# A change to a kernel

A Trainium2 kernel in raw Bass. Each change is traced through the code before it is run; then its result is given, and at the end why.

## The inputs

From the reference program:

~~~python
D_MODEL = 1024
BATCH = 1
SEQ = 256
DEPTH = 2
DEC_BATCH = 1
DEC_SEQ = 512
PAST_LEN = 128
N_MIXERS = 2
D_FF = 2816
FFN_RESIDUAL_WEIGHT = 0.5
CONV_WIDTH = 31
CONV_HALF = CONV_WIDTH // 2
N_HEADS = 8
QK_NOPE_DIM = 128
QK_ROPE_DIM = 64
V_HEAD_DIM = 128
Q_LORA_RANK = 384
KV_LORA_RANK = 256
ROPE_THETA = 10000.0
Q_BLOCK = 128
NORM_EPS = 1e-6
kernel_name = 'hybrid_conformer_mla_encoder'
_drawn_inputs = setup_inputs
def setup_inputs(seed: int = 0) -> dict:
    key = jax.random.key(seed)
    ks = iter(jax.random.split(key, 64))
    def w(shape, fan_in):
        return jax.random.normal(next(ks), shape, jnp.float32) * fan_in ** -0.5
    def g(n):
        return 1.0 + 0.01 * jax.random.normal(next(ks), (n,), jnp.float32)
    def b(n):
        return 0.01 * jax.random.normal(next(ks), (n,), jnp.float32)
    p = {}
    p['x_prompt'] = jax.random.normal(next(ks), (BATCH, SEQ, D_MODEL), jnp.float32)
    p['x_sample'] = jax.random.normal(next(ks), (DEC_BATCH, DEC_SEQ, D_MODEL), jnp.float32)
    def add_ffn(prefix):
        p[prefix + '_pre_g'] = g(D_MODEL)
        p[prefix + '_w_gate'] = w((D_MODEL, D_FF), D_MODEL)
        p[prefix + '_w_up'] = w((D_MODEL, D_FF), D_MODEL)
        p[prefix + '_w_down'] = w((D_FF, D_MODEL), D_FF)
        p[prefix + '_post_g'] = g(D_MODEL)
    add_ffn('l0_ffn1')
    p['l0_mix_pre_g'] = g(D_MODEL)
    p['l0_conv_w_pw1'] = w((D_MODEL, 2 * D_MODEL), D_MODEL)
    p['l0_conv_b_pw1'] = b(2 * D_MODEL)
    p['l0_conv_w_dw'] = w((CONV_WIDTH, D_MODEL), CONV_WIDTH)
    p['l0_conv_b_dw'] = b(D_MODEL)
    p['l0_conv_ln_g'] = g(D_MODEL)
    p['l0_conv_ln_b'] = b(D_MODEL)
    p['l0_conv_w_pw2'] = w((D_MODEL, D_MODEL), D_MODEL)
    p['l0_conv_b_pw2'] = b(D_MODEL)
    p['l0_mix_post_g'] = g(D_MODEL)
    add_ffn('l0_ffn2')
    add_ffn('l1_ffn1')
    p['l1_mix_pre_g'] = g(D_MODEL)
    p['l1_mla_w_dq'] = w((D_MODEL, Q_LORA_RANK), D_MODEL)
    p['l1_mla_q_norm_g'] = g(Q_LORA_RANK)
    p['l1_mla_w_uq'] = w((Q_LORA_RANK, N_HEADS * (QK_NOPE_DIM + QK_ROPE_DIM)), Q_LORA_RANK)
    p['l1_mla_w_dkv'] = w((D_MODEL, KV_LORA_RANK + QK_ROPE_DIM), D_MODEL)
    p['l1_mla_kv_norm_g'] = g(KV_LORA_RANK)
    p['l1_mla_w_uk'] = w((KV_LORA_RANK, N_HEADS * QK_NOPE_DIM), KV_LORA_RANK)
    p['l1_mla_w_uv'] = w((KV_LORA_RANK, N_HEADS * V_HEAD_DIM), KV_LORA_RANK)
    p['l1_mla_w_o'] = w((N_HEADS * V_HEAD_DIM, D_MODEL), N_HEADS * V_HEAD_DIM)
    p['l1_mix_post_g'] = g(D_MODEL)
    add_ffn('l1_ffn2')
    return p
def setup_inputs(seed=0):
    import zlib
    import numpy as np
    out = dict(_drawn_inputs(seed))
    spreads = {}
    factors = {'l0_ffn1_pre_g': 7.749,
     'l0_ffn1_post_g': 8.0,
     'l0_mix_pre_g': 7.321,
     'l0_conv_b_pw1': 4.33,
     'l0_conv_ln_g': 5.233,
     'l0_conv_ln_b': 4.063,
     'l0_mix_post_g': 7.168,
     'l0_ffn2_pre_g': 8.0,
     'l0_ffn2_post_g': 8.0,
     'l1_ffn1_pre_g': 8.0,
     'l1_ffn1_post_g': 8.0,
     'l1_mix_pre_g': 8.0,
     'l1_mla_q_norm_g': 8.0,
     'l1_mla_kv_norm_g': 8.0,
     'l1_mix_post_g': 64.0,
     'l1_ffn2_pre_g': 64.0,
     'l1_ffn2_post_g': 64.0,
     'l0_conv_b_dw': 4.219,
     'l0_conv_b_pw2': 3.575}
    for name, (base, spread) in spreads.items():
        noise = np.random.default_rng([zlib.crc32(name.encode()), seed]).standard_normal(out[name].shape)
        drawn = base * np.exp(spread * noise) if base else spread * noise
        out[name] = __import__('jax').numpy.asarray(drawn.astype(out[name].dtype))
    for name, factor in factors.items():
        out[name] = (out[name] * factor).astype(out[name].dtype)
    return out
~~~

## The kernel

This version passes the check below. Parts that the changes do not touch are left out, as marked.

~~~python
from contextlib import ExitStack
from itertools import count
import concourse.bass as bass
from concourse import mybir
F32 = mybir.dt.float32
F32R = mybir.dt.float32r
I32 = mybir.dt.int32
ALU = mybir.AluOpType
ACT = mybir.ActivationFunctionType
AX_X = mybir.AxisListType.X
P = 128
D_MODEL = 1024
KT = D_MODEL // P
D_FF = 2816
PROMPT, SAMPLE = 256, 512
TOK = PROMPT + SAMPLE
TILES = TOK // P
HALF = TOK // 2
WIDE = 512
EPS = 1e-6
SUBS = ("ffn", "conv", "ffn", "ffn", "mla", "ffn")
# ... lines 22 to 41 left out
PHASES = 4
# ... lines 43 to 46 left out
OUT_N = FAR + SAMPLE // PHASES
IN_N = OUT_N + STEPS - 1
NEAR, PHASE_TOK = PROMPT // PHASES, TOK // PHASES
GROUPS = PHASES * len(SPREAD_CHUNKS)
LATE = 6
HEADS = 8
NOPE, ROPE, VDIM = 128, 64, 128
Q_RANK, KV_RANK = 384, 256
QT, KVT = Q_RANK // P, KV_RANK // P
LAT = QT + KVT + 1
KV_COLS = KV_RANK + ROPE
PAIRS = HEADS // 2
# ... lines 59 to 64 stand in the diff
    return ROOT_GAIN / factor / float(count) ** 0.5
def root_eps(factor=1.0):
    return EPS * (ROOT_GAIN / factor) ** 2
def factor(b):
    return 0.5 if SUBS[b] == "ffn" else 1.0
# ... lines 70 to 72 left out
QN_UNIT, KV_UNIT = (3, 9, 11, 13), (8, 10, 12, 14)
UNIT0, SLOT, LOADED, UNIT, SUM_NO = [], [], [], {}, {}
def place_units():
    for b, kind in enumerate(SUBS):
        UNIT0.append(len(SLOT))
        free, turn = [list(range(4)), list(range(4, 8))], 0
        def group(names, loaded=4, after=(0, 1, 2, 3)):
            slots = free[turn % 2]
# ... lines 81 to 114 left out
def row_unit(b, c, h=0):
    if SUBS[b] == "ffn":
        return UNIT["row", b, c // 2 * 2, h]
    return UNIT0[b] + (2 * KT if SUBS[b] == "conv" else 15) + c
# ... lines 119 to 124 left out
PRE_ROW, POST_ROW, PW2_ROW, Q_ROW, KV_ROW, ROWS = 0, 6, 12, 13, 14, 15
PRODUCTS7 = (("A11", "B11"), ("S2", "T2"), ("A12", "B21"), ("S3", "T3"), ("S1", "T1"), ("A22", "T4"), ("S4", "B22"))
PAIR_UNIT = {"B11": (0, 0), "B21": (0, 1), "T3": (1, 0), "B22": (1, 1), "T1": (2, 0), "T2": (2, 1), "T4": (3, 0)}
PAIR_BANKS = ((0, 1, 2), (3, 6, 7))
# ... lines 129 to 140 left out
Q_KEYS = [(0, PROMPT) if t < 2 else (PROMPT, SAMPLE) for t in range(TILES)]
# ... lines 142 to 147 left out
        self.lat, self.lat_turn = {}, {}
# ... lines 149 to 156 left out
    def add(self, us, *step):
        self.steps.append(step)
        self.clock += us
    def free(self, unit, *event):
        self.freed[unit] = event
        self.free_at[unit] = self.clock
# ... lines 163 to 179 left out
def plan():
    s = Plan()
    def up(b, c, half, middle=()):
# ... lines 183 to 364 left out
    for b, kind in enumerate(SUBS):
# ... lines 366 to 414 left out
        else:
# ... lines 416 to 450 left out
            for t in range(TILES):
# ... lines 452 to 456 left out
                if t == 1:
                    s.weights(until=UNIT0[b] + KV_UNIT[0])
                if t in (2, 4):
                    s.add(1.6, "proj", 0, (t - 2) // 2)
            s.add(0.45, "rope_turn", 5)
            for i in range(2, 6):
                s.add(1.0, "proj", 0, i)
# ... lines 464 to 469 left out
                n, t, h = next(early)
                down(b, n, t, h, next(placed))
            for n in range(QK + 2):
# ... lines 473 to 486 stand in the diff
                    early_down()
                if n >= 2:
                    s.add(0.4, "probs_turn", n - 2)
                if n >= 5 and n % 2 == 1:
                    s.add(0.6, "value", (n - 5) // 2)
                    if n == 5 + 2 * (3 * (HEADS - 1) - 1):
                        for i in range(4, 7):
                            s.free(UNIT0[b] + i, "attention", 3 * (HEADS - 1))
# ... lines 495 to 497 left out
            s.free(UNIT0[b] + 7, "attention", QK // 2)
            for n, t, h in early:
                down(b, n, t, h, next(placed))
            s.weights(until=row_unit(b, 7))
# ... lines 502 to 505 left out
def trunk(nc, x_in, weights, vectors, rows, rope_in, spread_in, bias_in, ident_in, y_out, x_kept):
    work = plan()
    with ExitStack() as ctx:
        place, spot = [(nc.sbuf_base + 31) // 32 * 32], {}
# ... lines 510 to 516 left out
        def over(name, shape, offset, dt=F32):
            return nc.alloc_sbuf_tensor_at(name, shape, dt, offset=offset)
# ... lines 519 to 528 left out
        g_post = sbuf("g_post", [P, D_MODEL])
        act_out = sbuf("act_out", [P, 2, WIDE])
# ... lines 531 to 533 left out
        rope = sbuf("rope", [P, TILES, 2, ROPE])
# ... lines 535 to 538 left out
        spare = (place[0] + 31) // 32 * 32
        room = nc.sbuf_usable_end - spare
# ... lines 541 to 551 left out
        blank = over("blank", [P, 2 * P], spot["hid"])
        cin = over("cin", [P, CIN_SLOTS, D_MODEL], spot["y"])
        co = over("co", [P, KT, TOK], spot["hid"])
        pacc = over("pacc", [P, 2, CONV_OUT], spare)
        spread_w_at = (spare + 2 * CONV_OUT * 4 + 31) // 32 * 32
        spread_w = over("spread_w", [P, 2, SPREAD * GROUP], spread_w_at)
        spread_at = spread_w_at + 2 * SPREAD * GROUP * 4
        late_spread_w = over("late_spread_w", [P, GROUPS - LATE, SPREAD * GROUP], spot["xn"])
        out_bias = over("out_bias", [P, GROUPS], spread_at)
        phased = [over(f"phased{i}", [P, PHASES, IN_N], spot[n]) for i, n in enumerate(("g_pre", "g_post"))]
        tap_out = [t[:, 0:CONV_OUT] for t in (y[:, 4, :], y[:, 5, :], junk)]
        xh = over("xh", [P, 2, D_MODEL], spare)
        zs = over("zs", [P, 2, KT, P], spare + 2 * D_MODEL * 4)
        lat_tok = over("lat_tok", [P, TILES, Q_RANK + KV_RANK], spare)
        lat = over("lat", [P, 2, LAT, TOK], spot["y"], F32R)
        lat_g = over("lat_g", [P, Q_RANK + KV_RANK], spot["hid"] + 4 * TOK * 4)
        qn = over("qn", [P, 2, 2, TOK], spot["hid"] + 4 * TOK * 4, F32R)
# ... lines 569 to 577 stand in the diff
               over("pt0_lo", [P, KEYS, 2 * P], spot["w_stage"] + 7 * D_MODEL * 4, F32R)],
# ... lines 579 to 585 stand in the diff
        pre_loaded, post_loaded, lat_g_loaded = sem("pre_loaded"), sem("post_loaded"), sem("lat_g_loaded")
        w_loaded = [sem(f"w_loaded{s}") for s in range(RING)]
        w_rounded, w_split = sem("w_rounded"), sem("w_split")
        up_full, act_done, prod_done, h_hi, up_done = (
            sem(n) for n in ("up_full", "act_done", "prod_done", "h_hi", "up_done"))
        out_full, y_done, y_sq, y_gain, x_done, x_sq = (
            sem(n) for n in ("out_full", "y_done", "y_sq", "y_gain", "x_done", "x_sq"))
# ... lines 593 to 612 left out
        proj_full, proj_hi, proj_done = sem("proj_full"), sem("proj_hi"), sem("proj_done")
# ... lines 614 to 616 left out
        pv_full, o_hi, o_done, stored = sem("pv_full"), sem("o_hi"), sem("o_done"), sem("stored")
        def cols(half):
            return slice(half * HALF, (half + 1) * HALF)
        def toks(t):
            return slice(t * P, (t + 1) * P)
# ... lines 622 to 654 left out
        def wait_free(engine, u):
# ... lines 656 to 666 left out
            elif what == "proj":
                engine.wait_ge(proj_full, n)
            else:
                engine.wait_ge(pv_full, n)
        def qr(h, i, rows_, cols_):
            return xn[rows_, i, h + 1, cols_] if h + 1 < HEADS else qr7[i][rows_, cols_]
# ... lines 673 to 679 stand in the diff
            def places(i):
                even = [(xn[0:ROPE, i, 1:8:2, toks(t)], (0, 4))]
                odd = [(xn[ROPE:P, i, 2:7:2, toks(t)], (0, 3)), (qr7[i][ROPE:P, toks(t)].rearrange(
                    "p (a n) -> p a n", a=1), (3, 1))]
# ... lines 684 to 707 left out
        def _(sp):
            def row(to, n, loaded):
                sp.dma_start(to, rows[n:n + 1, :].broadcast_to([P, D_MODEL])).then_inc(loaded, 16)
            def load(u):
                sp.dma_start(w_stage[:, SLOT[u], :], weights[WHERE[u]]).then_inc(w_loaded[SLOT[u]], 16)
            def load_x(t):
                sp.dma_start(x[:, t, :], x_in[toks(t), :]).then_inc(x_loaded[t], 16)
# ... lines 715 to 741 left out
            row(g_pre[:, :], PRE_ROW, pre_loaded)
# ... lines 743 to 754 left out
            row(g_post[:, :], POST_ROW, post_loaded)
            sp.dma_start(vec[:, :], vectors).then_inc(vec_loaded, 16)
            sp.dma_start(rope[:, :, :, :], rope_in).then_inc(rope_loaded, 16)
            load(6)
# ... lines 759 to 771 stand in the diff
                    sp.wait_ge(pair_done, 4 * (CHUNKS - PLAIN) // 2)
                    sp.dma_start(out_bias[:, :], bias_in).then_inc(bias_loaded, 16)
                    load_spread(0)
                    load_spread(1)
                if u == UNIT0[2]:
                    sp.wait_ge(y_done, work.out_start[1] + 2 * TILES)
                    row(g_pre[:, :], PRE_ROW + 2, pre_loaded)
                if u == UNIT0[4] + LATENT_W:
                    sp.wait_ge(out_full, work.out_end[3])
                    sp.dma_start(lat_g[:, 0:Q_RANK], rows[Q_ROW:Q_ROW + 1, 0:Q_RANK].broadcast_to([P, Q_RANK])
                                 ).then_inc(lat_g_loaded, 16)
                    sp.dma_start(lat_g[:, Q_RANK:], rows[KV_ROW:KV_ROW + 1, 0:KV_RANK].broadcast_to([P, KV_RANK])
# ... lines 784 to 789 stand in the diff
                    for r in range(PHASES):
                        send(3, r)
                elif u == row_unit(1, 1):
                    load_spread(2)
                    load_spread(3)
                elif u == row_unit(1, 3):
# ... lines 796 to 800 left out
                elif u == row_unit(1, 7):
# ... lines 802 to 810 left out
            for t in range(TILES - 1):
                sp.wait_ge(x_done, norm_no(5, t) + 1)
                sp.dma_start(y_out[toks(t), :], x[:, t, :]).then_inc(stored, 16)
            for h in range(2):
                sp.wait_ge(x_done, norm_no(5, TILES - 1) + 1 + h)
                sp.dma_start(y_out[toks(TILES - 1), half_row(h)], x[:, TILES - 1, half_row(h)]).then_inc(stored, 16)
            sp.wait_ge(stored, 16 * (TILES + 1))
        @block.gpsimd
        def _(pool):
            done = [0, 0]
            for kind, *at in work.steps:
# ... lines 822 to 825 left out
                if kind == "rope_q" and at[0] < 4:
# ... lines 827 to 829 left out
                    for h in (2 * at[0], 2 * at[0] + 1):
                        other = own_rows(h + 1)
                        for i in range(2):
# ... lines 833 to 835 left out
                            pool.memset(qr(h, i, other, slice(0, TOK)).bitcast(F32), 0.0).then_inc(blanks, 1)
                elif kind == "split":
# ... lines 838 to 845 left out
                    pool.tensor_tensor(w_lo[:, s, 0:n], w_stage[:, s, 0:n], w_hi[:, s, 0:n].bitcast(F32),
                                       ALU.subtract).then_inc(w_split, 1)
                elif kind == "sums":
# ... lines 849 to 853 left out
                    pool.tensor_tensor(t12[:, 0:WIDE], b2[:, 0:WIDE], b1[:, 0:WIDE], ALU.subtract).then_inc(w_sum, 1)
                    pool.wait_ge(w_sum, n + 1)
                    pool.tensor_tensor(t12[:, WIDE:], b2[:, WIDE:], t12[:, 0:WIDE], ALU.subtract).then_inc(w_sum, 1)
                    pool.tensor_tensor(b2[:, 0:WIDE], b2[:, WIDE:], b2[:, 0:WIDE], ALU.subtract).then_inc(w_sum, 1)
                    pool.wait_ge(w_sum, n + 2)
                    pool.tensor_tensor(t4[:, 0:WIDE], b1[:, WIDE:], t12[:, WIDE:], ALU.subtract).then_inc(w_sum, 1)
                elif kind == "gain":
# ... lines 861 to 864 left out
                    if t == 0:
                        pool.wait_ge(post_loaded, 16 * (b + 1))
                    pool.tensor_tensor(y[:, t, :], y[:, t, :], g_post[:, :], ALU.mult).then_inc(y_gain, 1)
# ... lines 868 to 883 left out
                elif kind == "back":
                    t, = at
                    for i in range(2):
                        k = slice(4 * i, 4 * i + 4)
                        pool.wait_ge(ln_hi, 2 * t + i + 1)
                        pool.tensor_tensor(xn[:, 1, k, toks(t)], zs[:, t % 2, k, :], xn[:, 0, k, toks(t)].bitcast(F32),
                                           ALU.subtract).then_inc(ln_done, 1)
        @block.tensor
        def _(pe):
            def mm3(out, a, m, start, stop):
                pe.matmul(out, a[0], m[0], start=start, stop=False)
                pe.matmul(out, a[0], m[1], start=False, stop=False)
                return pe.matmul(out, a[1], m[0], start=False, stop=stop)
# ... lines 897 to 900 left out
            def both(t, k, c):
                return [t[:, i, k, c] for i in range(2)]
            def unit(u, c0, n):
                return [t[:, SLOT[u], c0:c0 + n] for t in (w_hi, w_lo)]
            def flat(s0, s1, c0, n):
                return [t[:, s0:s1, :].rearrange("p a n -> p (a n)")[:, c0:c0 + n] for t in (w_hi, w_lo)]
            def up(b, c, half, part, q):
                bank, u, r = 2 * (q % 2), column_unit(b, c), q - work.up_start[b]
# ... lines 909 to 916 left out
                for k in range(4 * part, 4 * part + 4):
                    for g in range(2):
                        mm = mm3(ps[:, bank + g, 0:HALF], unit(u + g, k * P, P), both(xn, k, cols(half)),
                                 k == 0, k == KT - 1)
                if part == 1:
                    mm.then_inc(up_full, 1)
            def winograd(b, c, g, i, m):
# ... lines 924 to 936 left out
                for k in range(4):
                    mm = mm3(ps[:, PAIR_BANKS[g][i % 3], 0:HALF], unit(u + unit_, column * WIDE + k * P, P),
                             [input_block(a, j, k) for j in range(2)], k == 0, k == 3)
                mm.then_inc(pair_full, 1)
            def down(b, n, t, h, j, d):
                c0, nc_ = blocks(b)[n]
                last = n == len(blocks(b)) - 1
                if SUBS[b] == "ffn":
                    if t == 0:
                        pe.wait_ge(w_split, row_unit(b, c0 + nc_ - 1, h) + 1)
# ... lines 947 to 953 stand in the diff
                    pe.wait_ge(ln_done, 2 * t + n + 1)
                else:
                    pe.wait_ge(o_done, 3 * (c0 + nc_ - 1) + t // 2 + 1)
# ... lines 957 to 965 left out
                for k in range(nc_):
                    if SUBS[b] == "mla" and (t, h) == (0, 0):
                        pe.wait_ge(w_split, row_unit(b, c0 + k) + 1)
                    if SUBS[b] == "ffn" and t in (0, 3) and h == 0:
# ... lines 970 to 973 left out
                    if SUBS[b] == "ffn":
                        src, w = both(hid, k, toks(t)), unit(row_unit(b, c0 + k, h), k % 2 * WIDE, WIDE)
                    else:
                        src, w = both(xn, c0 + k, toks(t)), unit(row_unit(b, c0 + k), h * WIDE, WIDE)
                    mm = mm3(ps[:, out_bank(b, last, j), :], src, w, k == 0, k == nc_ - 1)
                mm.then_inc(out_full, 1)
            def turn(b, t):
                no = norm_no(b, t)
                pe.wait_ge(xn_ready, no + 1)
                for i in range(2):
                    if t in (2, 4) and b > 0:
                        pe.wait_ge(y_done, work.out_end[b - 1] - (2 if t == 2 else 0))
                    elif t in (0, 1) and no > 0:
                        pe.wait_ge(turn_done, 2 * (no - 1) + i + 1)
                    elif t in (3, 5):
                        pe.wait_ge(turn_done, 2 * (no - 2) + i + 1)
                    for k in range(4):
                        mm = pe.transpose(ps[:, turn_bank(t) + i, k * P:(k + 1) * P],
                                          y[:, t, (4 * i + k) * P:(4 * i + k + 1) * P], ident[:, :])
                    mm.then_inc(turn_full, 1)
                if b == 0 and t < 3:
                    keep_busy(0, (5, 3, 2)[t], blank)
            def taps(c, r, g):
# ... lines 997 to 1002 left out
                for m in range(STEPS):
                    mm = pe.matmul(ps[:, 6 + r // 2, r % 2 * 2 * P:r % 2 * 2 * P + OUT_N],
                                   spread_of(g)[:, m * P:(m + 1) * P],
                                   phased[g // PHASES % 2][:, r, m:m + OUT_N], start=m == 0, stop=m == STEPS - 1)
                mm.then_inc(taps_full, 1)
            def stats(t):
# ... lines 1009 to 1015 left out
                for k in range(KT):
# ... lines 1017 to 1021 left out
                    if k in CHAINED_CHUNKS:
                        src = co[:, k, toks(t)] if t < 2 else co[:, k, PROMPT + t - 2:TOK:PHASES]
                    elif t < 2:
                        pe.transpose(out, co[:, k, (2 * t + 1) * PHASE_TOK - NEAR:(2 * t + 1) * PHASE_TOK + NEAR], ident[:, :])
                        out, src = out[0:NEAR, :], co[:, k, 2 * t * PHASE_TOK:2 * t * PHASE_TOK + NEAR]
                    else:
                        src = co[:, k, (t - 2) * PHASE_TOK + NEAR:(t - 1) * PHASE_TOK]
                    mm = pe.transpose(out, src, ident[:, :])
                mm.then_inc(ln_full, 1)
            def back(t):
                base = LN_BANKS[t % 3]
                for i in range(2):
                    pe.wait_ge(ln_xh, 2 * t + i + 1)
                    for k in range(4 * i, 4 * i + 4):
                        mm = pe.transpose(ps[:, base + i, k % 4 * P:(k % 4 + 1) * P],
                                          xh[:, t % 2, k * P:(k + 1) * P], ident[:, :])
                    mm.then_inc(ln_back, 1)
                if t == 0:
                    keep_busy(4, 10)
            def latent(which, t, i):
                pe.wait_ge(turn_done, 2 * norm_no(4, t + 1))
                pe.wait_ge(w_split, UNIT0[4] + (3 if which == "q" else 7))
# ... lines 1044 to 1048 left out
                for k in range(KT):
                    w = flat(0, 3, k * n, n) if which == "q" else flat(4, 8, k * n, n)
                    mm = mm3(ps[:, i % 4, 0:n], both(xn, k, toks(t)), w, k == 0, k == KT - 1)
                mm.then_inc(lat_full, 1)
            def lat_turn(which, t):
                pe.wait_ge(lat_done, work.lat[which, t] + 1)
# ... lines 1055 to 1059 left out
                bank, c0 = lat_bank(which, t), 0 if which == "q" else Q_RANK
                for k in range(3):
                    src = key_tok[t] if c0 + k * P == Q_RANK + KV_RANK else lat_tok[:, t, c0 + k * P:c0 + (k + 1) * P]
                    mm = pe.transpose(ps[:, bank, k * P:(k + 1) * P], src, ident[:, :])
                mm.then_inc(lat_turn_full, 1)
            def rope_q(t):
                pe.wait_ge(lat_turned, work.lat_turn["q", t] + 1)
                pe.wait_ge(w_split, UNIT0[4] + 8)
# ... lines 1068 to 1071 left out
                for k in range(QT):
                    mm = mm3(ps[:, t % 2, :], both(lat, k, toks(t)), flat(4, 8, KT * KV_COLS + k * WIDE, WIDE),
                             k == 0, k == QT - 1)
                mm.then_inc(rq_full, 1)
            def rope_turn(t):
                if t >= 2:
                    pe.wait_ge(qr_done, t - 1)
                keep_busy(6 + t % 2, {0: 9, 5: 12}.get(t, 0))
                pe.wait_ge(rq_done, t + 1)
                for p in range(PAIRS):
                    mm = pe.transpose(ps[:, 6 + t % 2, p * P:(p + 1) * P], act_out[:, t % 2, p * P:(p + 1) * P],
# ... lines 1083 to 1089 stand in the diff
                    pe.wait_ge(lat_done, 11 + no)
                    pe.wait_ge(lat_turned, work.lat_turn["q", 3 * no + 2] + 1)
                else:
                    pe.wait_ge(proj_done, no - 1)
                    pe.wait_ge(lat_turned, 2 * TILES)
                if i < 2:
                    u = UNIT0[4] + QN_UNIT[p]
                    pe.wait_ge(w_split, u + 1)
                    for k in range(QT):
                        mm = mm3(ps[:, bank, 0:HALF], unit(u, k * 2 * P + e, P), both(lat, k, cols(i)),
                                 k == 0, k == QT - 1)
                elif i < 4:
                    u = UNIT0[4] + KV_UNIT[p]
                    pe.wait_ge(w_split, u + 1)
                    for k in range(KVT):
                        mm = mm3(ps[:, bank, 0:HALF], unit(u, k * 4 * P + e, P), both(lat, QT + k, cols(i - 2)),
# ... lines 1106 to 1121 stand in the diff
                    pe.wait_ge(qr_done, TILES)
                else:
                    pe.wait_ge(s_exp, n - 1)
                out, ks = ps[:, n % 2, 0:nk], slice(k0, k0 + nk)
                mm3(out, [qn[:, h % 2, i, toks(t)] for i in range(2)],
                    [keys_of(h, i)[:, ks] for i in range(2)], True, False)
                mm3(out, [qr(h, i, slice(0, P), toks(t)) for i in range(2)], [lat[:, i, LAT - 1, ks] for i in range(2)],
                    False, True).then_inc(s_full, 1)
            def probs_turn(n):
# ... lines 1131 to 1134 left out
                for k in range(nk // P):
                    mm = pe.transpose(ps[:, 4 + n % 2, k * P:(k + 1) * P], probs[:, n % 3, k * P:(k + 1) * P],
                                      ident[:, :])
                mm.then_inc(pt_full, 1)
            def value(j):
# ... lines 1140 to 1147 stand in the diff
                    mm = mm3(ps[:, 6 + j % 2, 0:2 * P], [values_of(h, i)[:, k0 // P + k, :] for i in range(2)],
                             [pt[j % 2][i][:, k, :] for i in range(2)], k == 0, k == nk // P - 1)
                mm.then_inc(pv_full, 1)
            pe.wait_ge(blank_ready, 1)
# ... lines 1152 to 1185 left out
        def _(act):
            def split(u):
# ... lines 1188 to 1192 left out
                act.activation(w_hi[:, s, 0:n], w_stage[:, s, 0:n], ACT.Copy).then_inc(w_rounded, 1)
            def up(b, c, half, part, q):
                if part == 0:
                    return
                bank = 2 * (q % 2)
# ... lines 1198 to 1203 left out
                else:
                    act.activation(act_out[:, q % 2, 0:HALF], ps[:, bank, 0:HALF], ACT.Silu).then_inc(act_done, 1)
# ... lines 1206 to 1210 left out
            def winograd(b, c, g, i, m):
                no = m // 2
                if i == 0:
# ... lines 1214 to 1216 left out
                    act.activation(first_p[:, :], ps[:, PAIR_BANKS[g][0], 0:HALF], ACT.Copy).then_inc(pair_first, 1)
                elif i in (2, 4, 5, 6):
# ... lines 1219 to 1223 left out
                    else:
                        act.wait_ge(pair_prod, 4 * no + o + 1)
                        act.activation(hid[:, 0, hid_chunk(c) + chunk, cols(half)], ps[:, PAIR_BANKS[1][i % 3], 0:HALF],
                                       ACT.Copy).then_inc(pair_hi, 1)
            def block_sum(b, n):
                i, part = SUM_STEPS[n]
                if part == "s":
                    act.wait_ge(sum_step, 16 * FFNS.index(b) + n + 1)
                    act.activation(sums[i][:, 0], raw_sums[i][:, 1], ACT.Copy).then_inc(sum_hi, 1)
            def spill(b, t):
                act.wait_ge(xn_ready, norm_no(b, t) + 1)
                act.dma_start(x_kept[toks(t), :], x[:, t, :]).then_inc(spilled, 16)
            def reload(b):
                act.wait_ge(pair_full, 7 * work.pairs[b, CHUNKS - 2, 1] + 4)
                for t in range(TILES):
                    act.dma_start(x[:, t, :], (x_kept if b > 0 else x_in)[toks(t), :]).then_inc(x_loaded[t], 16)
            squares = [(x_loaded[0], 0)]
            def squared(ins, done, n):
                ins.then_inc(done, 1)
# ... lines 1243 to 1264 left out
            def turn(b, t):
                for i in range(2):
                    act.wait_ge(turn_full, 2 * norm_no(b, t) + i + 1)
                    act.activation(xn[:, 0, 4 * i:4 * i + 4, toks(t)], ps[:, turn_bank(t) + i, :].rearrange(
                        "p (a n) -> p a n", a=4), ACT.Copy).then_inc(turn_hi, 1)
# ... lines 1270 to 1286 left out
            def back(t):
                base = LN_BANKS[t % 3]
                for i in range(2):
# ... lines 1290 to 1292 left out
                    for k in range(4 * i, 4 * i + 4):
                        ins = act.activation(zs[:, t % 2, k, :], ps[:, base + i, k % 4 * P:(k % 4 + 1) * P],
                                             ACT.Silu, bias=v("ln_b", k), scale=v("ln_g", k))
                    ins.then_inc(ln_act, 1)
                    act.wait_ge(ln_act, 2 * t + i + 1)
                    act.activation(xn[:, 0, 4 * i:4 * i + 4, toks(t)], zs[:, t % 2, 4 * i:4 * i + 4, :], ACT.Copy
                                   ).then_inc(ln_hi, 1)
            def latent(which, t, i):
                n = Q_RANK if which == "q" else KV_RANK
# ... lines 1302 to 1305 left out
            def lat_turn(which, t):
                k0, bank = 0 if which == "q" else QT, lat_bank(which, t)
                act.wait_ge(lat_turn_full, work.lat_turn[which, t] + 1)
                act.activation(lat[:, 0, k0:k0 + 3, toks(t)], ps[:, bank, 0:3 * P].rearrange(
                    "p (a n) -> p a n", a=3), ACT.Copy).then_inc(lat_hi, 1)
            def rope_turn(t):
                act.wait_ge(rq_turn_full, t + 1)
                for e, (hi, _) in enumerate(rope_places(t)):
                    for to, (p0, n) in hi:
# ... lines 1315 to 1331 stand in the diff
                if n >= 3:
                    act.wait_ge(pt_full, n - 2)
                act.activation(probs[:, n % 3, 0:nk], ps[:, n % 2, 0:nk], ACT.Exp, bias=soft[:, 1, n % 3:n % 3 + 1],
                               scale=SCALE, accum_out=soft[:, 2, n % 3:n % 3 + 1]).then_inc(s_exp, 1)
            def probs_turn(n):
                nt, j = Q_KEYS[n % 6][1] // P, n // 2
# ... lines 1338 to 1340 left out
                act.activation(pt[j % 2][0][:, 0:nt, n % 2 * P:(n % 2 + 1) * P], ps[:, 4 + n % 2, 0:nt * P].rearrange(
                    "p (a n) -> p a n", a=nt), ACT.Copy).then_inc(pt_hi, 1)
            def value(j):
                act.wait_ge(pv_full, j + 1)
                q0 = j % 3 * 2 * P
                act.activation(xn[:, 0, j // 3, q0:q0 + 2 * P], ps[:, 6 + j % 2, 0:2 * P], ACT.Copy).then_inc(o_hi, 1)
            vec_waited = False
            for kind, *at in work.steps:
                if kind == "up" and SUBS[at[0]] == "conv" and not vec_waited:
# ... lines 1350 to 1396 left out
        def _(dve):
            steps = [0]
            dve.memset(blank[:, :], 0.0).then_inc(blank_ready, 1)
            def stepped(ins):
                steps[0] += 1
                ins.then_inc(newton, 1)
# ... lines 1403 to 1626 left out
            def chain(c, j):
# ... lines 1628 to 1637 left out
                else:
                    dve.wait_ge(tap_done, CHAINED[c] + j)
                    ins = dve.scalar_tensor_tensor(taps_sum(), halves(tap_in(chunk, j)), w, taps_sum(), ALU.mult, ALU.add)
                ins.then_inc(tap_done, 1)
            def convolved(c):
# ... lines 1643 to 1645 left out
                for to, n, a, f in ((0, PROMPT, 0, 0), (PROMPT, PART - SEG, 0, SEG), (PROMPT + PART - SEG, PART, 1, 0)):
# ... lines 1647 to 1651 left out
                    ins = dve.scalar_tensor_tensor(out, one, v("b_dw", chunk), two, ALU.add, ALU.add)
                ins.then_inc(conv_done, 1)
            def stats(t):
# ... lines 1655 to 1665 left out
                for i in range(2):
                    dve.tensor_scalar(xh[:, t % 2, half_row(i)], ps[:, base + i, :], c[0], c[7],
                                      ALU.subtract, ALU.mult).then_inc(ln_xh, 1)
            parts = [0]
            def roped(ins):
                parts[0] += 1
                ins.then_inc(rope_part, 1)
            def lat_norm(which, t):
# ... lines 1674 to 1676 left out
                src = ps[:, i % 4:i % 4 + 2, :]
# ... lines 1678 to 1690 left out
                for j in range(2):
                    ins = dve.scalar_tensor_tensor(lat_tok[:, t + j, c0:c0 + n], src[:, j, 0:n], both_c[j][7],
                                                   lat_g[:, c0:c0 + n], ALU.mult, ALU.mult)
                    if not q:
# ... lines 1695 to 1698 left out
                        ins = dve.tensor_tensor(keys[:, t + j, :].rearrange("p (o n) -> p o n", o=2), a, b_, ALU.add)
                    ins.then_inc(lat_done, 1)
            def lat_turn(which, t):
                k0, bank = 0 if which == "q" else QT, lat_bank(which, t)
                dve.wait_ge(lat_hi, work.lat_turn[which, t] + 1)
                dve.tensor_tensor(lat[:, 1, k0:k0 + 3, toks(t)], ps[:, bank, 0:3 * P].rearrange("p (a n) -> p a n", a=3),
                                  lat[:, 0, k0:k0 + 3, toks(t)].bitcast(F32), ALU.subtract).then_inc(lat_turned, 1)
            def rope_q(t):
                at = ROPE // 2
                src = ps[:, t % 2, :].rearrange("p (h n) -> p h n", h=HEADS)
                tmp = act_out[:, t % 2, :].rearrange("p (h n) -> p h n", h=HEADS)
                def table(which, f, n):
                    return rope[:, t, which:which + 1, f:f + n].broadcast_to([P, HEADS, n])
# ... lines 1712 to 1714 left out
                roped(dve.tensor_tensor(tmp[:, :, 0:at], src[:, :, at:], table(1, 0, at), ALU.mult))
                roped(dve.tensor_tensor(tmp[:, :, at:], src[:, :, 0:at], table(1, at, at), ALU.mult))
                dve.wait_ge(rope_part, parts[0])
                roped(dve.tensor_tensor(src, src, table(0, 0, ROPE), ALU.mult))
                dve.wait_ge(rope_part, parts[0])
                dve.tensor_tensor(tmp, src, tmp, ALU.add).then_inc(rq_done, 1)
            def rope_turn(t):
                dve.wait_ge(qr_hi, t + 1)
                for e, places in enumerate(rope_places(t)):
                    for (hi, (p0, n)), (lo, _) in zip(*places):
# ... lines 1725 to 1741 stand in the diff
                dve.tensor_reduce(soft[:, 0, s:s + 1], ps[:, n % 2, 0:nk], AX_X, ALU.max).then_inc(s_max, 1)
                dve.wait_ge(s_max, n + 1)
                dve.tensor_scalar(soft[:, 1, s:s + 1], soft[:, 0, s:s + 1], -SCALE, None, ALU.mult).then_inc(s_nmax, 1)
# ... lines 1745 to 1751 left out
            def probs_turn(n):
                nt, j = Q_KEYS[n % 6][1] // P, n // 2
                dve.wait_ge(pt_hi, n + 1)
                to = [pt[j % 2][i][:, 0:nt, n % 2 * P:(n % 2 + 1) * P] for i in range(2)]
                dve.tensor_tensor(to[1], ps[:, 4 + n % 2, 0:nt * P].rearrange("p (a n) -> p a n", a=nt),
                                  to[0].bitcast(F32), ALU.subtract).then_inc(pt_done, 1)
            def value(j):
                q0 = j % 3 * 2 * P
                dve.wait_ge(o_hi, j + 1)
                dve.tensor_tensor(xn[:, 1, j // 3, q0:q0 + 2 * P], ps[:, 6 + j % 2, 0:2 * P],
                                  xn[:, 0, j // 3, q0:q0 + 2 * P].bitcast(F32), ALU.subtract).then_inc(o_done, 1)
# ... lines 1763 to 1842 left out
    for kind, pre in WEIGHT_SETS:
# ... lines 1844 to 1909 left out
    rope = np.stack([np.concatenate([cos, cos], 1), np.concatenate([-sin, sin], 1)], 1)
    rope = rope.reshape(TILES, P, 2, ROPE).transpose(1, 0, 2, 3)
# ... lines 1912 to 1924 left out
~~~

## The check

Each version is built for the chip and then run in the instruction-level simulator with its race detector on. The run must end, and the outputs must be finite and agree with the reference within bounds. A version can fail by a data race, a semaphore race, a deadlock, NaN or inf, wrong values, a read of memory that it has not written, or a refusal by the build. The simulator fills memory that was never written with NaN and refuses most reads of bytes that still belong to an earlier tile.

## Change 1, to the kernel above

~~~diff
--- before.py
+++ after.py
@@ -59,6 +59,13 @@
 SCALE = float(NOPE + ROPE) ** -0.5
 KEYS = SAMPLE // P
 QK = 6 * HEADS
+VALUES = (4, 5, 6)
+def proj_no(h, i):
+    return 11 * (h // 2) + (7 if h % 2 else 0) + i
+def proj_slots(h):
+    if h % 2 == 0:
+        return [(h, VALUES[2])] + ([(h + 1, i) for i in range(4)] if h + 1 < HEADS else [])
+    return [(h + 1, i) for i in range(6)] if h + 1 < HEADS else []
 SEED = float(0x5F3759DF - (1 << 31))
 ROOT_GAIN = 1024.0 / 27.0
 def square_scale(count, factor=1.0):
@@ -473,14 +480,11 @@
                 h, i = n // 6, n % 6
                 if n < QK:
                     s.add(1.1, "score", n)
-                    if h + 1 < HEADS:
-                        s.add(1.2, "proj", h + 1, i)
-                        p = (h + 1) // 2
-                        if (h + 1) % 2 == 1:
-                            if i == 1:
-                                s.free(UNIT0[b] + QN_UNIT[p], "proj", 6 * (h + 1) + 2)
-                            if i == 5:
-                                s.free(UNIT0[b] + KV_UNIT[p], "proj", 6 * (h + 1) + 6)
+                    if i < len(proj_slots(h)):
+                        h_, i_ = proj_slots(h)[i]
+                        s.add(1.2, "proj", h_, i_)
+                        if h_ % 2 == 1 and i_ in (1, 3):
+                            s.free(UNIT0[b] + (QN_UNIT if i_ == 1 else KV_UNIT)[h_ // 2], "proj", proj_no(h_, i_) + 1)
                 if 1 <= n <= QK:
                     s.add(0, "divide", n - 1)
                 if n >= QK - 6:
@@ -569,9 +573,12 @@
         keys = over("keys", [P, TILES + 2, P], spot["hid"] + 4 * TOK * 4 + 2 * TOK * 4)
         kn = over("kn", [P, 2, 2, TOK], spot["w_hi"] + 4 * D_MODEL * 4, F32R)
         val = over("val", [P, 2, 2, TILES, VDIM], spot["w_stage"] + 4 * D_MODEL * 4, F32R)
+        third_val = [over("third_val_hi", [P, TILES, VDIM], spot["rope"], F32R),
+                     over("third_val_lo", [P, TILES, VDIM], spot["act_out"], F32R)]
         last_kn = over("last_kn", [P, 2, TOK], spot["y"] + LAT * TOK * 4, F32R)
-        last_val = [over("last_val_hi", [P, TILES, VDIM], spot["y"] + (LAT + 2) * TOK * 4, F32R),
-                    over("last_val_lo", [P, TILES, VDIM], spot["act_out"], F32R)]
+        last_val = [over("last_val_hi", [P, TILES, VDIM], spot["g_post"], F32R),
+                    over("last_val_lo", [P, TILES, VDIM],
+                         spare + 3 * SAMPLE * 4 + 2 * KEYS * 2 * P * 4, F32R)]
         qr7 = [over("qr7_hi", [P, TOK], spot["g_pre"], F32R), over("qr7_lo", [P, TOK], spot["junk"], F32R)]
         probs = over("probs", [P, 3, SAMPLE], spare)
         pt = [[over("pt0_hi", [P, KEYS, 2 * P], spot["w_hi"] + 7 * D_MODEL * 4, F32R),
@@ -579,7 +586,8 @@
               [over("pt1_hi", [P, KEYS, 2 * P], spare + 3 * SAMPLE * 4, F32R),
                over("pt1_lo", [P, KEYS, 2 * P], spare + 3 * SAMPLE * 4 + KEYS * 2 * P * 4, F32R)]]
         assert room >= max(spread_at - spare + GROUPS * 4, 4 * D_MODEL * 4,
-                           TILES * (Q_RANK + KV_RANK) * 4, 3 * SAMPLE * 4 + 2 * KEYS * 2 * P * 4), room
+                           TILES * (Q_RANK + KV_RANK) * 4,
+                           3 * SAMPLE * 4 + 2 * KEYS * 2 * P * 4 + TILES * VDIM * 4), room
         ps = ctx.enter_context(nc.psum_tensor("ps", [P, 8, WIDE], F32))
         x_loaded = [sem(f"x_loaded{t}") for t in range(TILES)]
         vec_loaded, ident_loaded, rope_loaded = sem("vec_loaded"), sem("ident_loaded"), sem("rope_loaded")
@@ -673,7 +681,11 @@
         def keys_of(h, i):
             return last_kn[:, i, :] if h == HEADS - 1 else kn[:, h % 2, i, :]
         def values_of(h, i):
-            return last_val[i][:, :, :] if h == HEADS - 1 else val[:, h % 2, i, :, :]
+            if h == HEADS - 1:
+                return last_val[i][:, :, :]
+            return third_val[i][:, :, :] if h % 3 == 2 else val[:, h % 3, i, :, :]
+        def projected_values(bank, e):
+            return ps[:, bank, :].rearrange("p (a h n) -> p a h n", a=2, h=2)[:, :, e, :]
         def own_rows(h):
             return slice(h % 2 * ROPE, (h % 2 + 1) * ROPE)
         def rope_places(t):
@@ -759,13 +771,13 @@
             load(7)
             for u in [i for i in range(RING, UNITS) if LOADED[i]]:
                 for b, kind in enumerate(SUBS):
-                    middle = UNIT0[b] + (KV_UNIT[1] if kind == "mla" else 9)
-                    if kind == "conv":
+                    middle = UNIT0[b] + 9
+                    if kind in ("conv", "mla"):
                         continue
                     if u == middle and b > 0:
                         sp.wait_ge(y_gain, TILES * b)
                         row(g_post[:, :], POST_ROW + b, post_loaded)
-                    if u == middle and kind != "mla" and b + 1 < len(SUBS):
+                    if u == middle and b + 1 < len(SUBS):
                         sp.wait_ge(xn_ready, TILES * (b + 1))
                         row(g_pre[:, :], PRE_ROW + b + 1, pre_loaded)
                 if u == UNIT0[1] + 12:
@@ -784,6 +796,7 @@
                                  ).then_inc(lat_g_loaded, 16)
                 wait_free(sp, u)
                 if u == row_unit(4, 7):
+                    row(g_post[:, :], POST_ROW + 4, post_loaded)
                     row(g_pre[:, :], PRE_ROW + 5, pre_loaded)
                 load(u)
                 if u == UNIT0[1] + 15:
@@ -947,7 +960,7 @@
                 elif j == 0 and SUBS[b] == "conv":
                     pe.wait_ge(w_split, row_unit(b, c0 + nc_ - 1) + 1)
                 if SUBS[b] == "mla" and (n, t, h) == (0, 0, 0):
-                    pe.wait_ge(proj_done, 6 * HEADS)
+                    pe.wait_ge(proj_done, proj_no(HEADS - 1, 3) + 1)
                 if SUBS[b] == "ffn":
                     pass
                 elif SUBS[b] == "conv":
@@ -1083,7 +1096,8 @@
                                       ident[:, :])
                 mm.then_inc(rq_turn_full, 1)
             def proj(h, i):
-                no, bank, p, e = 6 * h + i, 2 + i % 2, h // 2, h % 2 * P
+                no = proj_no(h, i)
+                bank, p, e = 2 + no % 2, h // 2, h % 2 * P
                 if no == 4:
                     keep_busy(0, 5)
                 if no < 2:
@@ -1106,16 +1120,16 @@
                                  k == 0, k == KVT - 1)
                 else:
                     u = UNIT0[4] + KV_UNIT[p]
-                    for t in range(4) if i == 4 else range(4, 6):
+                    for j in range(2):
                         for k in range(KVT):
-                            mm = mm3(ps[:, bank, t % 4 * P:(t % 4 + 1) * P], both(lat, QT + k, toks(t)),
-                                     unit(u, k * 4 * P + 2 * P + e, P), k == 0, k == KVT - 1)
+                            mm = mm3(ps[:, bank, j * 2 * P:(j + 1) * 2 * P], both(lat, QT + k, toks(2 * (i - 4) + j)),
+                                     unit(u, k * 4 * P + 2 * P, 2 * P), k == 0, k == KVT - 1)
                 mm.then_inc(proj_full, 1)
             def score(n):
                 h, t = n // 6, n % 6
                 k0, nk = Q_KEYS[t]
                 if t == 0:
-                    pe.wait_ge(proj_done, 6 * h + 4)
+                    pe.wait_ge(proj_done, proj_no(h, 4))
                     pe.wait_ge(blanks, 2 * h + 2)
                 if n < 2:
                     pe.wait_ge(rq_done, 5 + n)
@@ -1140,8 +1154,8 @@
                 h = j // 3
                 k0, nk = Q_KEYS[2 * (j % 3)]
                 pe.wait_ge(pt_done, 2 * j + 2)
-                if j % 3 == 0:
-                    pe.wait_ge(proj_done, 6 * h + 6)
+                if j % 6 == 0:
+                    pe.wait_ge(proj_done, proj_no(h, VALUES[2]) + 1)
                 if j >= 2:
                     pe.wait_ge(o_done, j - 1)
                 for k in range(nk // P):
@@ -1315,17 +1329,18 @@
                         ins = act.activation(to, turned_pairs(t, e, p0, n), ACT.Copy)
                 ins.then_inc(qr_hi, 1)
             def proj(h, i):
-                no, bank = 6 * h + i, 2 + i % 2
+                no = proj_no(h, i)
+                bank = 2 + no % 2
                 act.wait_ge(proj_full, no + 1)
                 if i < 2:
-                    to, src = qn[:, h % 2, 0, cols(i)], ps[:, bank, 0:HALF]
+                    ins = act.activation(qn[:, h % 2, 0, cols(i)], ps[:, bank, 0:HALF], ACT.Copy)
                 elif i < 4:
-                    to, src = keys_of(h, 0)[:, cols(i - 2)], ps[:, bank, 0:HALF]
+                    ins = act.activation(keys_of(h, 0)[:, cols(i - 2)], ps[:, bank, 0:HALF], ACT.Copy)
                 else:
-                    t0, nt = (0, 4) if i == 4 else (4, 2)
-                    to = values_of(h, 0)[:, t0:t0 + nt, :]
-                    src = ps[:, bank, 0:nt * P].rearrange("p (a n) -> p a n", a=nt)
-                act.activation(to, src, ACT.Copy).then_inc(proj_hi, 1)
+                    for e in range(2):
+                        ins = act.activation(values_of(h + e, 0)[:, 2 * (i - 4):2 * (i - 3), :],
+                                             projected_values(bank, e), ACT.Copy)
+                ins.then_inc(proj_hi, 1)
             def score(n):
                 nk = Q_KEYS[n % 6][1]
                 act.wait_ge(s_nmax, n + 1)
@@ -1725,17 +1740,17 @@
                         ins = dve.tensor_tensor(lo, turned_pairs(t, e, p0, n), hi.bitcast(F32), ALU.subtract)
                 ins.then_inc(qr_done, 1)
             def proj(h, i):
-                no, bank = 6 * h + i, 2 + i % 2
+                no = proj_no(h, i)
+                bank = 2 + no % 2
                 dve.wait_ge(proj_hi, no + 1)
-                if i < 2:
-                    to, src = [qn[:, h % 2, j, cols(i)] for j in range(2)], ps[:, bank, 0:HALF]
-                elif i < 4:
-                    to, src = [keys_of(h, j)[:, cols(i - 2)] for j in range(2)], ps[:, bank, 0:HALF]
+                if i < 4:
+                    to = [qn[:, h % 2, j, cols(i)] if i < 2 else keys_of(h, j)[:, cols(i - 2)] for j in range(2)]
+                    ins = dve.tensor_tensor(to[1], ps[:, bank, 0:HALF], to[0].bitcast(F32), ALU.subtract)
                 else:
-                    t0, nt = (0, 4) if i == 4 else (4, 2)
-                    to = [values_of(h, j)[:, t0:t0 + nt, :] for j in range(2)]
-                    src = ps[:, bank, 0:nt * P].rearrange("p (a n) -> p a n", a=nt)
-                dve.tensor_tensor(to[1], src, to[0].bitcast(F32), ALU.subtract).then_inc(proj_done, 1)
+                    for e in range(2):
+                        to = [values_of(h + e, j)[:, 2 * (i - 4):2 * (i - 3), :] for j in range(2)]
+                        ins = dve.tensor_tensor(to[1], projected_values(bank, e), to[0].bitcast(F32), ALU.subtract)
+                ins.then_inc(proj_done, 1)
             def score(n):
                 nk, s = Q_KEYS[n % 6][1], n % 3
                 dve.wait_ge(s_full, n + 1)
~~~

### Trace

1. Hunks in order.
- Constants: `VALUES`, `proj_no`, `proj_slots` define a new numbering of projections.
- Plan: each score step issues `proj_slots(h)[i]`; the frees use `proj_no(h_, i_) + 1`.
- Buffers: `third_val` on `rope` and `act_out`; `last_val` moves to `g_post` and to `spare + 14336`.
- Assert: the last term grows by `TILES * VDIM * 4` = 3072 bytes.
- `values_of`, `projected_values`: slot choice among three, and a view [P, 2, 2, 128] of a PSUM bank.
- SP: the mla `g_post` load moves from unit 10 of block 4 to `row_unit(4, 7)`.
- PE, ACT, DVE `proj`: bank `2 + no % 2`; i = 4, 5, 6 make values of two heads.
- `score`, `value`, `down`: new `proj_done` thresholds.

2. Do the numbers match the issue order? Even h gives 11(h/2) + 0..6, odd gives 11(h//2) + 7..10. Before the loop come (0,0)..(0,5) = 0..5. In the loop, h=0 issues (0,6)=6, (1,0..3)=7..10; h=1 issues (2,0..5)=11..16; h=2 issues (2,6)=17, (3,0..3)=18..21; h=6 issues (6,6)=39, (7,0..3)=40..43; h=7 issues none. The sequence is contiguous, 44 in all, and each engine increments once per projection. `down` waits for `proj_no(7, 3) + 1` = 44, which is reached.

3. Can a bank be rewritten early? Projection `no` uses bank 2 or 3 by parity, and PE waits `proj_done >= no - 1`, that is, DVE has finished `no - 2`, the last user of that bank. ACT reads first, DVE after `proj_hi >= no + 1`. ACT's next projection reads the other bank. No two engines meet in one bank.

4. Is the value matmul right? For j, k it writes `ps[:, bank, j*256:(j+1)*256]` from lat tokens `2*(i-4)+j` and weights `k*4*P + 2*P` of width 256. The earlier form took `2*P + e` with e = 0 or 128, so the 256 columns are the two heads side by side. The view `(a h n)` with a=2, h=2 selects head e of both token tiles: [P, 2, 128], equal in shape to `[:, 2*(i-4):2*(i-3), :]`. i = 4, 5, 6 cover tiles 0–1, 2–3, 4–5. The start of group j=1 clears the written-bits of the bank after group j=0 has finished accumulating; the Trainium skill on PSUM says data are kept and only bits are cleared. Values stay right.

5. ACT now makes two copies but only the second carries `proj_hi`; DVE likewise with `proj_done`. Can DVE read head h's hi part before the first copy is done? The Trainium skill's PSUM page says ScalarE and VectorE queues are strict FIFO, and engine-attached updates fire on completion, so the later instruction's increment covers the earlier one. In SBUF, DVE's e=0 operation reads only what ACT wrote. The operands are legal: one PSUM input, one SBUF input, all starting at partition 0.

6. Who occupies each value slot? Heads 0, 3, 6 use val[0]; 1, 4 use val[1]; 2, 5 third_val; 7 last_val. Tightest reuse: head 3 is written into val[0] by proj(2,4) at n=10. Head 0 is read by value(0..2) at n=5, 7, 9. ACT's `value(2)` waits `pv_full >= 3` at n=9, ahead of proj(2,4) in its stream; DVE's `value(2)` waits `o_hi >= 3`. Ordered. Head 5 into third_val at n=22: head 2 is read by value(6..8), n=17, 19, 21, the last waited at n=21. Head 4 into val[1] at n=22: head 1 ended at n=15. Head 6 into val[0] at n=34: head 3 ended at n=27.

7. Are values ready for their readers? `if j % 6 == 0` waits `proj_no(h, 6) + 1` with h even: j=0 waits 7, issued at n=0; j=6 at n=17 waits 18, issued at n=12; j=18 waits 40, issued at n=36. An odd head's values came with its even partner, and PE is in order past that wait. Nothing is missed.

8. Do `score` waits hold? `proj_no(h, 4)` is 11p+4 for even h: projections 0..3 done. For odd h it is 11p+11: through (h,3). score(6) waits 11; (1,3) is issued at n=4. score(12) waits 15; (2,3) is issued at n=9. No wait on a later step.

9. qn and kn reuse: proj(2,0) at n=6 writes qn[0] after score(5), whose `s_nmax` ACT has already waited for; proj(3,0) at n=13 follows score(11). proj(2,2) at n=8 writes kn[0] after head 0's scores. `last_kn` lies on lat's lo rows 0 and 1 (offset `LAT * TOK * 4`), which proj(7,0) and (7,1) read; (7,2) writes it, and ACT has waited `proj_full` of (7,1). The old `last_val_hi` lay on lat[1,2], which (7,0) would still read; the move takes it away.

10. third_val on `rope` (6·2·64 = 768 floats, exactly 6·128) and `act_out` (1024 floats). First write n=10. Earlier readers: DVE `rope_q(5)` and PE `rope_turn(5)`; ACT's `rope_turn(5)` waited `rq_turn_full >= 6`, which follows `rq_done >= 6`. DVE follows by `proj_hi`. Block 5's act_out writes come after ACT's value(17). Closed.

11. last_val_hi on `g_post`, first written at n=34. Pool's gain for block 3 read it before the block-4 norm and turn of every tile; latents of all tiles precede these projections. The new load stands after `wait_free(sp, u)` for `row_unit(4, 7)`. Does that cover value(23)? The only printed free that covers it is `s.free(UNIT0[b] + 7, "attention", QK // 2)`, meaning `pv_full >= 24`. The slot map is in left-out lines. `pt0_hi` sits in slot 7, and `qr7_hi` in `g_pre`, reloaded at the same point, needs every score finished.

12. Does the late load starve or miscount? Pool's gain for block 4 waits `post_loaded >= 80`; the load depends on attention, not on gain, so no cycle. Block 5's load at `UNIT0[5] + 9` comes later in u and waits `y_gain >= 30`. The dropped `y_gain >= 24` wait is implied by the chain through attention.

13. last_val_lo spans spare+14336..17408. `lat_tok` reaches 15360; PE read it before `lat_turned >= 12`, long before n=34. xh and zs end at 16384, in the conv block. pt1 ends exactly at 14336. Against the assert, the printed maximum was at least 16384 and is now at least 17408; `room` cannot be formed from the printed lines.

14. Frees: unit Q of pair p after (odd,1), KV after (odd,3); both follow the values, which need KV, at i=4..6 of the even head. The last free now comes at n=40 rather than 41, before early downs at n=42; the Q one moves from 37 to 38. `weights` is left out.

15. No fault was found. The riskiest access is the write of head 3 into val[0] at n=10, closed by `act.wait_ge(pv_full, j + 1)` in value(2). Left over are the unseen room (H) and the unseen slot map. The forecast is a pass.

Verdict before the run: it passes the check (chance of passing: 82 in 100).

### Result

The version passed the check. It also gave the right result on a Trainium2 chip.

## Why change 1 passed

A near version failed with a data race:

~~~text
RaceCondition: Single-core race (core 0)
READ(last_val_hi_99) without proper synchronization with prior op WRITE(g_post_57) that updates post_loaded to 80, but this READ only waited on post_loaded >= 64. The prior op is SDMA packets on HWDGE queue of SP (qSPDynamicHW) engines 0,1,2,3,4,5,6,7,8,9,10,11,12,13,14,15 (#346 on engine 0).
Prior Instruction I-719 :  SP DMACopy wait:S[y_gain]>=24 out=[dt.float32@g_post_57_set:[[1024, 128], [1, 1024]]] in=[dt.float32@rows_set+10240:[[0, 128], [1, 1024]]] queue=qSPDynamicHW mode=Copy oob_is_err=True cce_op=AluOpType.bypass single_packet=False ant_dge_precooked=True  update:S[post_loaded]+=16
[cut]
~~~

From that version to this one:

~~~diff
--- before.py
+++ after.py
@@ -772,11 +772,11 @@
             for u in [i for i in range(RING, UNITS) if LOADED[i]]:
                 for b, kind in enumerate(SUBS):
-                    middle = row_unit(4, 7) if kind == "mla" else UNIT0[b] + 9
-                    if kind == "conv":
+                    middle = UNIT0[b] + 9
+                    if kind in ("conv", "mla"):
                         continue
                     if u == middle and b > 0:
                         sp.wait_ge(y_gain, TILES * b)
                         row(g_post[:, :], POST_ROW + b, post_loaded)
-                    if u == middle and kind != "mla" and b + 1 < len(SUBS):
+                    if u == middle and b + 1 < len(SUBS):
                         sp.wait_ge(xn_ready, TILES * (b + 1))
                         row(g_pre[:, :], PRE_ROW + b + 1, pre_loaded)
@@ -797,4 +797,5 @@
                 wait_free(sp, u)
                 if u == row_unit(4, 7):
+                    row(g_post[:, :], POST_ROW + 4, post_loaded)
                     row(g_pre[:, :], PRE_ROW + 5, pre_loaded)
                 load(u)
~~~

The change puts `last_val_hi` on `spot["g_post"]`, so the block-4 row of `g_post` must not land until head 7's values have been used. They are written by proj(6,4) to (6,6) (plan steps 34 to 36) and read up to `value(23)`.

The passing version issues `row(g_post[:, :], POST_ROW + 4, post_loaded)` after `wait_free(sp, u)` for `row_unit(4, 7)`. Likely that wait is `pv_full >= 24`, from `s.free(UNIT0[b] + 7, "attention", QK // 2)`; the slot map is left out. A matmul's increment fires on completion, by the PSUM page, so all reads of `last_val_hi` are then over.

The near version issued the same load above `wait_free`, behind `sp.wait_ge(y_gain, TILES * b)` as the only wait of its own beyond SP's waits for earlier units; it is the message's `S[y_gain]>=24`. Block 3's gains order nothing against attention. The reader of `last_val_hi` knew only `post_loaded >= 64`, while this DMA raises it to 80. The message does not name that instruction: likely DVE's `proj` or PE's `value`.

The deciding rule is the message's: SP's DMA write and another engine's read of the same bytes need a semaphore between them. In the earlier kernel `last_val` lay in `y` and `act_out`, so the early load met nothing. The near version's harm on a chip is not run.

The trace in hindsight. The decisive step is 11: it sets the late load against `value(23)` and names the wait of 24 on `pv_full`. It rests on the left-out slot map and `wait_free` branches, as it partly admits, and step 15 then ranks the write of val[0] at n=10 as riskiest, although the load of `g_post` was the place a near version broke.

Recounted: 44 projections, the thresholds 7, 18 and 40, the n of each slot's reuse, the offsets 14336, 15360 and 17408, and the frees at 38 and 40 all agree.

The pass settles both open doubts: `room` suffices, and the wait at `row_unit(4, 7)` orders the load.

To carry over. When a buffer is laid over a region that a DMA later refills, check that the refill is issued after a wait on the last reader of the new tenant, not only after the old tenant's last use.
